# A change to a kernel

A Trainium2 kernel in raw Bass. Each change is traced through the code before it is run; then its result is given, and at the end why.

## The inputs

From the reference program:

~~~python
D_MODEL = 1024
BATCH = 1
SEQ = 128
DEPTH = 1
DEC_BATCH = 1
DEC_SEQ = 1024
PAST_LEN = 128
GRID_W = 64
H_A = 8
DK_A = 128
DV_A = 128
D_QK = H_A * DK_A
D_VA = H_A * DV_A
CHUNK = 64
CONV_K = 4
CONV_PAD_L = 2
D_B = 1024
NB_B = 8
BW_B = D_B // NB_B
LRU_C = 8.0
EPS = 1e-6
OFF_QKV = 2 * D_QK + D_VA
OFF_ZA = OFF_QKV + D_VA
OFF_XB = OFF_ZA + D_B
OFF_ZB = OFF_XB + D_B
IN_COLS = OFF_ZB + 4 * H_A
kernel_name = 'hybrid_gdn_rglru_prefix_diffusion_step'
~~~

The reference program's inputs, by name, type and shape:

~~~text
x_prompt: float32 [1, 128, 1024]
x_sample: float32 [1, 1024, 1024]
state_a_fwd: float32 [1, 1, 8, 128, 128]
state_a_bwd: float32 [1, 1, 8, 128, 128]
state_b_fwd: float32 [1, 1, 1024]
state_b_bwd: float32 [1, 1, 1024]
c: float32 [1, 1024]
c_ctx: float32 [1024]
norm_w: float32 [1, 1024]
w_mod: float32 [1, 1024, 3072]
b_mod: float32 [1, 3072]
w_in: float32 [1, 1024, 6176]
conv_a_w: float32 [1, 4, 3072]
conv_a_b: float32 [1, 3072]
a_log_fwd: float32 [1, 8]
dt_bias_fwd: float32 [1, 8]
a_log_bwd: float32 [1, 8]
dt_bias_bwd: float32 [1, 8]
onorm_a_w: float32 [1, 128]
conv_b_w: float32 [1, 4, 1024]
conv_b_b: float32 [1, 1024]
lru_wa_fwd: float32 [1, 8, 128, 128]
lru_ba_fwd: float32 [1, 1024]
lru_wx_fwd: float32 [1, 8, 128, 128]
lru_bx_fwd: float32 [1, 1024]
lru_lambda_fwd: float32 [1, 1024]
lru_wa_bwd: float32 [1, 8, 128, 128]
lru_ba_bwd: float32 [1, 1024]
lru_wx_bwd: float32 [1, 8, 128, 128]
lru_bx_bwd: float32 [1, 1024]
lru_lambda_bwd: float32 [1, 1024]
w_proj_a: float32 [1, 1024, 1024]
w_proj_b: float32 [1, 1024, 1024]
w_gate: float32 [1, 1024, 2048]
b_gate: float32 [1, 2048]
w_out: float32 [1, 1024, 1024]
final_norm_w: float32 [1024]
~~~

## The kernel

This version passes the check below. Parts that the changes do not touch are left out, as marked.

~~~python
from contextlib import ExitStack
import concourse.bass as bass
import numpy as np
from concourse import mybir
F32 = mybir.dt.float32
F32R = mybir.dt.float32r
ALU = mybir.AluOpType
ACT = mybir.ActivationFunctionType
AX = mybir.AxisListType
P = 128
D = 1024
KT = D // P
H = 8
CTX, LAT = 128, 1024
TOK = CTX + LAT
NT = TOK // P
TG = 3
NG = NT // TG
GW = TG * P
DIRS = 2
NI = NT * DIRS
# ... lines 22 to 26 left out
RAW = PAD_L + CTX + GAP + LAT + 1
CONV = RAW - GAP
# ... lines 29 to 31 left out
PA_CONV = 0
PA_NORM = 120
PB = 128
PB_LRU = PB
PB_GATE = PB + 88
# ... lines 37 to 39 left out
G_NEGCUM, G_BETA, G_EXPCUM, G_EXPREST, G_EXPALL = range(5)
GR_NEGCUM, GR_EXPCUM = range(2)
# ... lines 42 to 50 left out
class Resident:
    def __init__(self, nc, ctx):
        sb = lambda name, shape, dt=F32: ctx.enter_context(nc.sbuf_tensor(name, shape, dt))
        self.ident = sb("ident", [P, P + 1])
        self.par = sb("par", [P, 3 * P])
# ... lines 56 to 61 stand in the diff
        self.newb = sb("new_state_b_cols", [P, DIRS, H])
    def column(self, kind, h, d, t):
        return self.gates[:, kind, d, h, t:t + 1]
class Shared:
    def __init__(self, nc, ctx):
        sb = lambda name, shape, dt=F32: ctx.enter_context(nc.sbuf_tensor(name, shape, dt))
# ... lines 68 to 70 left out
        with nc.sbuf_tensor("o_w_hi4", [P, D], F32R) as self.hi4, nc.sbuf_tensor("o_w_lo4", [P, D], F32R) as self.lo4:
# ... lines 72 to 87 left out
def keep_busy(pe, out, ident, n):
    for _ in range(n):
        pe.matmul(out, ident, ident, start=True, stop=True)
# ... lines 91 to 100 left out
def gate_weights_in(sp, A, W, i):
    for k, name in enumerate(("lru_wa_fwd", "lru_wx_fwd", "lru_wa_bwd", "lru_wx_bwd")):
        sp.dma_start(W.gw[:, k, :], A[name][0, i]).then_inc(W.sems["gw_in"], 16)
def front_stage(nc, R, A, oa, rows, decay_rows, gate_rows, W):
    with ExitStack() as ctx:
# ... lines 106 to 110 left out
        B = 32
        Q = P // B
        BB = B * B
        wst, whi, wlo, dt = W.wst[:, 0], W.whi, W.wlo, W.dt
        R.gates = sb("gates", [P, 5, DIRS, H, NT])
        k2 = sb("d_k", [P, 2, CONV])
        q2 = sb("d_q", [P, CONV])
        v2 = sb("d_v", [P, CONV])
        row2 = sb("d_row2", [P, RAW])
        cb_ = sb("d_cb", [P, CONV])
        kn = sb("d_kn", [P, NT, P])
        vt = sb("d_vt", [P, NT, P])
        umat = sb("d_u", [P, NI, P])
        w1 = sb("d_w1", [P, NI, P])
        w2 = sb("d_w2", [P, NI, P])
        kq = sb("d_kq", [P, NI, P])
        with nc.sbuf_tensor("wg_hl", [P, KT, 8 * H], F32R) as wghl:
            pass
        wghi, wglo = wghl[:, :, 0:4 * H], wghl[:, :, 4 * H:8 * H]
        qg = sb("d_qg", [P, DIRS, NT, P])
# ... lines 131 to 137 stand in the diff
        tri, ones_, gfeat, dec_rows = (kqf[:, 0:512], kqf[:, 512:640], kqf[0:8 * H, 640:640 + TOK],
                                       kqf[0:HT, 640 + TOK:NI * P].rearrange("p (a c) -> p a c", a=4))
        qgf = qg[:, :, :, :].rearrange("p d t c -> p (d t c)")
        rows_in_ = qgf[:, 512:896].rearrange("p (a c) -> p a c", a=3)
        graw = qgf[:, 896:1184].rearrange("p (t n) -> p t n", t=NT)
        gam = qgf[:, 1184:1328].rearrange("p (d h t) -> p d h t", d=DIRS, h=H)
# ... lines 144 to 153 stand in the diff
        craw = sb("c_cols", [P, 2, KT])
        gain = sb("gain", [P, 2, KT])
        shift = sb("shift", [P, 2, KT])
        ss, ms, rstd = (sb(n, [P, NT]) for n in ("ss", "ms", "rstd"))
# ... lines 158 to 175 left out
        bank = [ctx.enter_context(nc.psum_tensor(f"db{i}", [P, 512], F32)) for i in range(8)]
# ... lines 177 to 185 left out
        vinv = lambda d, t: (w1, w2)[d][:, d * NT + t, :]
        einv = lambda d, t: (w2, w1)[d][:, d * NT + t, :]
        rc = (slice(0, 3 * B), slice(B, P))
        S = {n: sem("d_" + n) for n in (
            "w_in", "w_hi", "w_lo",  "proj_mm", "proj_out", "clear", "taps", "tap0", "silu", "sq_q", "ssq_mm", "ssq",
            "kt", "ssk", "kn", "ssk4", "nc", "root", "kk", "u", "bf", "bb", "bin", "uz", "x_set", "t1", "t2",
# ... lines 192 to 198 stand in the diff
        S["oa_store"], S["st_store"] = W.sems["oa_store"], W.sems["st_store"]
        w_in = A["w_in"][0].rearrange("(k p) n -> p k n", p=P)
        conv_a = A["conv_a_w"][0].rearrange("a (r p) -> (a r) p", p=P)
        row1 = lambda name: A[name][0].rearrange("(r p) -> r p", p=P)
        bcast = lambda name: A[name].broadcast_to([P, H])
        sources = [
            (0, 0, conv_a, 96), (0, 96, row1("conv_a_b"), 24), (0, 120, row1("norm_w"), KT),
            (1, 0, A["conv_b_w"][0].rearrange("a (r p) -> (a r) p", p=P), 32), (1, 32, row1("conv_b_b"), 8),
# ... lines 207 to 210 left out
            (2, 0, A["c_ctx"].rearrange("(r p) -> r p", p=P), 8), (2, 8, row1("c"), 8),
            (2, 16, A["state_b_fwd"][0, 0].rearrange("(r p) -> r p", p=P), 8),
            (2, 24, A["state_b_bwd"][0, 0].rearrange("(r p) -> r p", p=P), 8),
            (2, 32, row1("b_mod")[0:2 * KT, :], 2 * KT),
        ]
        small = [(dtb[:, 0, :], bcast("dt_bias_fwd")), (dtb[:, 1, :], bcast("dt_bias_bwd")),
# ... lines 217 to 222 stand in the diff
        PRE, PERW = 3, 4
        X1 = PRE + PERW * (H - 1) + 3
        STEPS = NT
        block_of = lambda h, c: PRE + PERW * h + (c if h < H - 1 or c < 2 else 2)
        column_of = [D, 0, 2 * D]
        for h_ in range(H):
            column_of += ([c * D + (h_ + 1) * P for c in QKV] if h_ < H - 1 else [4 * D, 5 * D]) + [3 * D + h_ * P]
        column_of.append(4 * D + P)
        def low_done(eng, j):
            h, c = divmod(j - PRE, PERW)
            if j == X1:
                eng.wait_ge(S["w_lo"], PRE + 2 * H + 1)
            elif j < PRE or c < 2 or j == 0:
                eng.wait_ge(S["w_lo"], j + 1 if j < PRE else PRE + 2 * h + c + 1)
            else:
                eng.wait_ge(S["w_lod"], 2 * h + c - 1)
        def proj_bank(gi):
            return bank[{NG: 1, NG + 1: 6, NG + 2: 7, 2 * NG: 0}.get(gi, 6 + gi % 2)]
        x_bank = lambda t, a: bank[6 - t % 2 * 2 + a]
# ... lines 242 to 249 left out
        def back_parts(level):
            return ((0, NT),) if level == 1 else ((0, 5), (5, NT))
# ... lines 252 to 258 stand in the diff
            return bank[(0, 1, 3)[n % NG]]
        def front_sync(sp):
            def load(j):
                if j:
                    low_done(sp, j - 1)
                sp.dma_start(wst[:, :, :], w_in[:, :, column_of[j]:column_of[j] + P]).then_inc(S["w_in"], 16)
            def decay_in(h):
                for d in range(DIRS):
                    src = decay_rows[GR_NEGCUM * DIRS + d, h * NT:(h + 1) * NT, :].rearrange("t p -> (t p)").unsqueeze(0)
                    sp.dma_start(dt[:, d * NT:(d + 1) * NT, :].rearrange("p t c -> p (t c)"),
                                 src.broadcast_to([P, NT * P])).then_inc(S["gr_in"], 16)
            def state_in(h):
                if h:
                    sp.wait_ge(S["ov"], h * STEPS * DIRS)
                for d, name in enumerate(("state_a_fwd", "state_a_bwd")):
                    sp.dma_start(state[:, d, :], A[name][0, 0, h]).then_inc(S["st_in"], 16)
            def store_branch(h):
                sp.wait_ge(S["fin"], (h + 1) * NF)
                sp.dma_start(oa[h * P:(h + 1) * P, :], cc).then_inc(S["oa_store"], 16)
# ... lines 278 to 308 stand in the diff
            for dst, src in consts:
                sp.dma_start(dst, src).then_inc(S["consts_in"], 16)
            load(2)
            load(3)
# ... lines 313 to 316 left out
            def gate_rows_in(ks):
                for k in ks:
                    if k == 0:
                        sp.wait_ge(S["taps"], 3 * H)
# ... lines 321 to 328 left out
            for h in range(H):
# ... lines 330 to 349 left out
                for d in (1, 0):
# ... lines 351 to 353 left out
                    src = decay_rows[GR_EXPCUM * DIRS + d, h * NT + 1:(h + 1) * NT, :].rearrange("t p -> (t p)")
                    sp.dma_start(qg[:, d, 1:NT, :].rearrange("p t c -> p (t c)"),
                                 src.unsqueeze(0).broadcast_to([P, LAT])).then_inc(S[f"eg_in{d}"], 16)
# ... lines 357 to 373 left out
                for d, name in enumerate(("new_af", "new_ab")):
                    sp.dma_start(A[name][0, 0, h], state0[:, d, :]).then_inc(S["st_store"], 16)
            low_done(sp, X1)
            sp.dma_start(W.wst[:, 0], w_in[:, :, 5 * D + P:5 * D + 2 * P]).then_inc(W.sems["w_in1"], 16)
            store_branch(H - 1)
            sp.wait_ge(S["gl_out"], 16)
        def front_gpsimd(pool):
            pool.memset(rows_in_, 0.0).then_inc(S["rows_zero"], 1)
# ... lines 382 to 384 left out
            for t in range(NT):
                pool.wait_ge(S["x_sq"], t + 1)
                pool.tensor_scalar(ms[:, t:t + 1], ss[:, t:t + 1], 1.0 / D, EPS, ALU.mult, ALU.add).then_inc(S["x_ms"], 1)
                pool.wait_ge(S["x_ms"], t + 1)
                pool.tensor_tensor(rstd[:, t:t + 1], ms[:, t:t + 1], half[:, 0, t:t + 1], ALU.pow
                                   ).then_inc(S["x_rstd"], 1)
# ... lines 391 to 394 left out
            def low(j):
                pool.wait_ge(S["w_hi"], j + 1)
                pool.tensor_tensor(wlo[:, j % 2], wst[:, :, :], whi[:, j % 2].bitcast(F32),
                                   ALU.subtract).then_inc(S["w_lo"], 1)
# ... lines 399 to 405 left out
            def set_identity(h):
# ... lines 407 to 411 left out
                pool.memset(xmat, 0.0).then_inc(S["x_set"], 1)
                pool.wait_ge(S["x_set"], 2 * h + 1)
# ... lines 414 to 426 stand in the diff
            select_decays(0)
            for h in range(H):
# ... lines 429 to 438 left out
                pool.wait_ge(S["bf"], (h + 1) * Q)
                pool.wait_ge(S["bb"], (h + 1) * Q)
# ... lines 441 to 445 left out
                pool.wait_ge(S["uz"], (h + 1) * Q)
# ... lines 447 to 471 left out
        def front_scalar(act):
            def high(j):
                act.wait_ge(S["w_in"], 16 * j + 16)
                if j >= 2:
                    act.wait_ge(S["proj_mm"], (j - 1) * NG)
                act.activation(whi[:, j % 2], wst[:, :, :], ACT.Copy).then_inc(S["w_hi"], 1)
            def evac(j, g, dst):
                gi = j * NG + g
                act.wait_ge(S["proj_mm"], gi + 1)
                for at, lo, hi in spans(g):
                    ins = act.activation(dst[:, at:at + hi - lo], proj_bank(gi)[:, lo:hi], ACT.Copy)
# ... lines 483 to 514 left out
            def first_tap(h, s):
                dst, c, src = (k2[:, h % 2, :], v2[:, :], q2[:, :])[s], QKV[s], row_of(h - 1, s)
                par = lambda a: R.par[:, PA_CONV + (a * 3 + c) * H + h:PA_CONV + (a * 3 + c) * H + h + 1]
# ... lines 518 to 525 left out
                act.activation(dst, src[:, 0:CONV], ACT.Identity, scale=par(0), bias=par(4)).then_inc(S["tap0"], 1)
            def silu(h, s):
                act.wait_ge(S["taps"], order(h, s) + 1)
                dst = (k2[:, h % 2, :], v2[:, :], q2[:, :])[s]
                act.activation(dst, dst, ACT.Silu).then_inc(S["silu"], 1)
            def silu_value(h, half):
                cs = (slice(0, HALF_ROW), slice(HALF_ROW, CONV))[half]
                act.wait_ge(S["taps"], order(h, 1) + 1)
                ins = act.activation(v2[:, cs], v2[:, cs], ACT.Silu)
                if half:
                    ins.then_inc(S["silu"], 1)
            def square_q(h):
                act.wait_ge(S["silu"], order(h, 2) + 1)
                act.activation(cb_[:, :], q2[:, :], ACT.Square).then_inc(S["sq_q"], 1)
# ... lines 540 to 544 left out
            def branch_sums(h):
# ... lines 546 to 548 left out
                for t in range(NT):
                    src = kacc[:, 0, :] if t == 0 else bank[(t - 1) // 4][:, (t - 1) % 4 * P:((t - 1) % 4 + 1) * P]
                    act.activation(cb_[:, t * P:(t + 1) * P], src, ACT.Square, accum_out=sso[:, t:t + 1]
                                   ).then_inc(S["osq"], 1)
            def branch_scale(h):
                act.wait_ge(S["ro"], h + 1)
                for t in range(NT):
                    src = kacc[:, 0, :] if t == 0 else bank[(t - 1) // 4][:, (t - 1) % 4 * P:((t - 1) % 4 + 1) * P]
                    act.activation(kacc[:, t, :], src, ACT.Copy, scale=ro[:, t:t + 1]).then_inc(S["kacc"], 1)
            def z_silu(h):
                act.wait_ge(S["proj_out"], (block_of(h, 3) + 1) * NG)
                z = row_of(h, 3)[:, PAD_L:PAD_L + CONV]
                act.activation(z, z, ACT.Silu).then_inc(S["z2"], 1)
            act.dma_start(R.ident[:, :], A["consts"][:, M_ID * P:(M_ID + 1) * P + 1]).then_inc(S["ident_in"], 16)
            act.wait_ge(S["c_done"], 1)
            act.activation(sct[:, :], craw[:, :, :].rearrange("p a k -> p (a k)"), ACT.Tanh, scale=0.5
                           ).then_inc(S["sil_c_t"], 1)
            def normalise(t):
# ... lines 567 to 597 stand in the diff
            act.wait_ge(S["clear"], 5)
            for g in range(NG):
                act.wait_ge(S["proj_mm"], g + 1)
                for at, lo, hi in spans(g):
                    ins = act.activation(row_of(-1, 0)[:, at:at + hi - lo], bank[2 + g][:, lo:hi], ACT.Copy)
                ins.then_inc(S["proj_out"], 1)
            high(2)
            evac(1, 0, row_of(-1, 2))
            act.wait_ge(S["gates_raw"], 1)
            act.activation(gu, gt, ACT.Exp, scale=-1.0).then_inc(S["act_exp"], 1)
            act.activation(ea[:, :, :], alog[:, :, :], ACT.Exp).then_inc(S["act_exp"], 1)
            act.wait_ge(S["gates_raw"], 2)
            act.activation(lu[:, :], lr[:, :], ACT.Exp, scale=-1.0).then_inc(S["act_exp"], 1)
# ... lines 611 to 613 left out
            for d in range(DIRS):
                act.activation(R.gates[:, G_BETA, d].rearrange("p h t -> p t h"),
                               graw[:, :, (2 * d + 1) * H:(2 * d + 2) * H], ACT.Tanh, scale=0.5).then_inc(S["act_th"], 1)
# ... lines 617 to 620 left out
            act.activation(flat(G_NEGCUM), bank[2][:, 0:NI * H], ACT.Copy, scale=-1.0).then_inc(S["cum_exp"], 1)
# ... lines 622 to 634 left out
            for h in range(H):
                last = h == H - 1
                for t in range(NT):
                    if t % TG == 0:
                        act.wait_ge(S["kt"], h * NG + t // TG + 1)
                    act.activation(kn[:, t, :], bank[2 + t // TG][:, t % TG * P:(t % TG + 1) * P], ACT.Square,
                                   accum_out=ssk[:, t:t + 1]).then_inc(S["ssk"], 1)
# ... lines 642 to 727 left out
                for s in range(STEPS):
# ... lines 729 to 738 left out
                    if s == 0:
                        for d in range(DIRS):
# ... lines 741 to 743 left out
                            act.activation(state0[:, d, :], bank[2 + 2 * d][:, P:2 * P], ACT.Copy).then_inc(S["st0"], 1)
                        act.wait_ge(S["ov"], (h * STEPS + 1) * DIRS)
                        act.activation(kacc[:, 0, :], bank[0][:, 0:P], ACT.Copy).then_inc(S["o0"], 1)
# ... lines 747 to 769 left out
        def front_tensor(pe):
            ident = R.ident[:, 0:P]
            ones = R.ident[:, P:P + 1]
            def project(j, g, ks=range(KT)):
# ... lines 774 to 779 left out
                ts = slice(g * GW, (g + 1) * GW)
# ... lines 781 to 785 left out
            def turned(out, src, g):
                for t in range(TG * g, TG * (g + 1)):
                    mm = pe.transpose(out[:, t % TG * P:(t % TG + 1) * P], src(t), ident)
# ... lines 789 to 791 left out
                    pe.wait_ge(S["kacc"], (h + 1) * NT)
                turned(out, lambda t: kacc[:, t, :], g).then_inc(S["ot"], 1)
# ... lines 794 to 847 stand in the diff
                    mm = pe.matmul(bank[2 + g][:, 0:GW], whi[:, 0, k, :], R.hlo[:, k, ts], start=False, stop=(k == KT - 1))
                    if k == KT - 1:
                        mm.then_inc(S["proj_mm"], 1)
                for g in range(NG):
# ... lines 852 to 857 stand in the diff
            for t in range(NT):
                mm = pe.transpose(gate_parts(t), gfeat[:, t * P:(t + 1) * P], R.ident[0:8 * H, 0:8 * H])
# ... lines 860 to 885 left out
            for h in range(H):
# ... lines 887 to 901 left out
                pe.wait_ge(S["kn"], h * NG + 1)
                gram(1, bank[2])
                pe.wait_ge(S["kn"], h * NG + 2)
                gram(2, bank[3])
                pe.wait_ge(S["kn"], h * NG + 3)
# ... lines 907 to 1065 left out
        def front_vector(dve):
# ... lines 1067 to 1071 left out
            def conv(h, s, taps):
# ... lines 1073 to 1075 left out
                for a in taps:
# ... lines 1077 to 1081 left out
                    else:
                        ins = dve.scalar_tensor_tensor(out=dst, in0=src[:, a:a + CONV], scalar=par(a),
# ... lines 1084 to 1088 left out
            def value_tap(h, a, half):
                par = R.par[:, PA_CONV + (a * 3 + QKV[1]) * H + h:PA_CONV + (a * 3 + QKV[1]) * H + h + 1]
# ... lines 1091 to 1095 left out
                ins = dve.scalar_tensor_tensor(out=v2[:, c0:c1], in0=row_of(h - 1, 1)[:, a + c0:a + c1], scalar=par,
# ... lines 1097 to 1099 left out
                elif half:
                    ins.then_inc(S["taps"], 1)
            def lru_tap(a):
                par = lambda at: R.par[:, PB_LRU + at * H:PB_LRU + at * H + 1]
                if a == 0:
                    dve.wait_ge(S["proj_out"], (block_of(H - 1, 0) + 1) * NG)
                    dve.wait_ge(S["kqt"], H * NG * DIRS)
                    ins = dve.tensor_scalar(W.xc, rows[:, 0, 0:CONV], par(0), par(4), ALU.mult, ALU.add)
                else:
                    dve.wait_ge(S["tap_x"], a)
                    ins = dve.scalar_tensor_tensor(out=W.xc, in0=rows[:, 0, a:a + CONV], scalar=par(a), in1=W.xc,
                                                   op0=ALU.mult, op1=ALU.add)
                ins.then_inc(S["tap_x" if a < TAPS - 1 else "xtaps"], 1)
# ... lines 1113 to 1117 left out
            def branch_out(h, g):
                dve.wait_ge(S["z2"], h + 1)
# ... lines 1120 to 1124 left out
            def low(j):
                dve.wait_ge(S["w_hi"], j + 1)
                dve.tensor_tensor(wlo[:, j % 2], wst[:, :, :], whi[:, j % 2].bitcast(F32),
                                  ALU.subtract).then_inc(S["w_lod"], 1)
            dve.wait_ge(S["c_t"], 1)
            dve.tensor_copy(craw[:, :, :].rearrange("p a k -> p (a k)"), bank[4][:, 0:2 * KT]).then_inc(S["c_done"], 1)
            dve.wait_ge(S["sil_c_t"], 1)
            dve.wait_ge(S["c_done"], 1)
# ... lines 1133 to 1136 left out
            xt = R.xt
            for t in range(NT):
                dve.wait_ge(S["x_t"], t + 1)
                for half_ in range(2):
                    ins = dve.tensor_copy(xt[:, 4 * half_:4 * half_ + 4, t * P:(t + 1) * P], v3(x_bank(t, half_)[:, :]))
                ins.then_inc(S["x_e"], 1)
            dve.wait_ge(S["rows_t"], 1)
            dve.tensor_copy(R.par[:, :], bank[4][:, 0:3 * P]).then_inc(S["par_done"], 1)
            dve.wait_ge(S["par_done"], 1)
            dve.tensor_scalar(R.par[:, PB + 40:PB + 72], R.par[:, PB + 40:PB + 72], 0.5, None, ALU.mult)
            dve.tensor_scalar(R.par[:, B_SCALE:B_SCALE + KT], R.par[:, B_SCALE:B_SCALE + KT], 1.0, None, ALU.add)
            link(dve.tensor_scalar(R.par[:, PB_GATE:PB_GATE + 16], R.par[:, PB_GATE:PB_GATE + 16], 0.5, None,
# ... lines 1149 to 1188 stand in the diff
            dve.tensor_copy(graw[:, 0:NT - 1, :], parts[:, :, 0:4 * H])
            link(dve.tensor_copy(graw[:, NT - 1, :], bank[5][:, 0:4 * H]))
            dve.tensor_tensor(graw[:, 0:NT - 1, :], graw[:, 0:NT - 1, :], parts[:, :, 4 * H:8 * H], ALU.add)
# ... lines 1192 to 1195 left out
            for d in range(DIRS):
                ins = dve.tensor_tensor(gx[:, :, d, :], graw[:, :, 2 * d * H:(2 * d + 1) * H],
# ... lines 1198 to 1221 left out
            for d in range(DIRS):
                ins = dve.tensor_tensor(gam[:, d], sp_[:, :, d, :].rearrange("p t h -> p h t"),
                                        ea[:, d, :].unsqueeze(2).broadcast_to([P, H, NT]), ALU.mult)
            ins.then_inc(S["gates_raw"], 1)
# ... lines 1226 to 1376 left out
def tail_stage(nc, R, A, oa, ob, gb, gate_rows, rows, W, F, x1_out):
    with ExitStack() as ctx:
# ... lines 1379 to 1385 left out
        with nc.sbuf_tensor("l_tg", [P, 4, CONV], F32) as tg:
# ... lines 1387 to 1390 left out
        with ExitStack() as early:
            eb = lambda name, shape, dt=F32R: early.enter_context(nc.sbuf_tensor(name, shape, dt))
# ... lines 1393 to 1395 left out
        with ExitStack() as early:
            eb = lambda name, shape: early.enter_context(nc.sbuf_tensor(name, shape, F32))
            a = eb("l_a", [P, DIRS, CONV])
            th = eb("l_th", [P, DIRS, CONV])
            z2 = eb("l_z2", [P, TOK])
# ... lines 1401 to 1407 left out
        ss = sb("o_ss", [P, 2])
# ... lines 1409 to 1412 left out
        bank = [ctx.enter_context(nc.psum_tensor(f"mb{i}", [P, 512], F32)) for i in range(8)]
# ... lines 1414 to 1420 left out
        HALF = D // 2
# ... lines 1422 to 1425 left out
        S = {n: sem("t_" + n) for n in (
            "mm", "xz_out", "gate", "gate_t", "fold", "nb", "scaled", "gb_out0", "gb_out1", "o_in0", "o_in1", "o_in2",
# ... lines 1428 to 1435 stand in the diff
            "tile": ("wg_lo", 1), "mix": ("g_mm", 1), "mix_hi": ("g_row", NG), "mix_lo": ("g_t", 1),
            "gate_in": ("c_in", 32), "half": ("g_copy", 1), "y_end": ("act_exp", 3), "ss_end": ("dve_w", 2),
            "fin_end": ("act_ln", 2), "store_end": ("consts_in", 32), "y": ("act_th", DIRS), "ss": ("gates_raw", 3),
# ... lines 1439 to 1443 left out
        w_in = A["w_in"][0].rearrange("(k p) n -> p k n", p=P)
# ... lines 1445 to 1488 left out
        par = lambda at, i: R.par[:, PB_LRU + at * H + i:PB_LRU + at * H + i + 1]
# ... lines 1490 to 1501 left out
            def load(j):
                if j >= 2:
                    sp.wait_ge(S["w_lo"], was["w_lo"] + j - 1)
                sp.dma_start(wst[:, slot(j), :, :], source(stream[j])).then_inc(S[f"w_in{j % 2}"], 16)
# ... lines 1506 to 1614 left out
                    pool.tensor_tensor(ss[:, c], ss_end[:, 0:1], ss_end[:, 1:2], ALU.add).then_inc(S["ss"], 1)
# ... lines 1616 to 1622 left out
            def high(item):
                j = place[item]
                act.wait_ge(S[f"w_in{j % 2}"], 16 * (j // 2 + 1))
                if item == 1:
                    act.wait_ge(S["x1_mm"], 1)
                elif 2 <= item < NB:
                    act.wait_ge(S["mm"], (item - 1) * NG)
                elif item == NB:
                    act.wait_ge(S["store"], was["store"] + 16 * H)
                    act.wait_ge(S["gb_out0"], 16 * KT // 2)
                    act.wait_ge(S["gb_out1"], 16 * KT // 2)
                elif item >= NB + KT - 2:
                    act.wait_ge(S["mm"], (item - KT + 1) * NG)
                act.activation(whi_of(item), wst[:, slot(j)], ACT.Copy).then_inc(S["w_hi"], 1)
# ... lines 1637 to 1870 left out
                dve.tensor_tensor(gwl[:, :, :], gw[:, :, :], gwh[:, :, :].bitcast(F32), ALU.subtract).then_inc(S["gw_lo"], 1)
# ... lines 1872 to 1992 left out
def build(nc, A):
# ... lines 1994 to 1996 left out
    decay_rows = nc.dram_tensor("decay_rows", (2 * DIRS, HT, P), F32, kind="Internal").ap()
    gate_rows = nc.dram_tensor("gate_rows", (2, D), F32, kind="Internal").ap()
    with ExitStack() as ctx:
        R = Resident(nc, ctx)
        rows = ctx.enter_context(nc.sbuf_tensor("padded_rows", [P, 2, RAW], F32))
        W = Shared(nc, ctx)
# ... lines 2003 to 2050 left out
~~~

## The check

Each version is built for the chip and then run in the instruction-level simulator with its race detector on. The run must end, and the outputs must be finite and agree with the reference within bounds. A version can fail by a data race, a semaphore race, a deadlock, NaN or inf, wrong values, a read of memory that it has not written, or a refusal by the build. The simulator fills memory that was never written with NaN and refuses most reads of bytes that still belong to an earlier tile. The race detector takes semaphore waits and drains, with what follows from them, as order. Queue order serves between TensorE's matmuls and transposes, except in the row-tile case below; on another engine it does not order a compute instruction's write after an earlier compute instruction's read, whatever the distance. It also counts as data races, when nothing orders them, two engines on one PSUM bank and 32-partition quadrant, reads included; two matmuls from different row tiles of one tiling mode into one bank and quadrant; and two Pool instructions in which different Q7 cores both read or both write the same 16 partitions, the cores being counted from each operand's start partition. A wait on an engine's compute instruction covers its earlier compute instructions. Most reads of SBUF or PSUM bytes last written under another tensor's name are refused, padding included.

## Change 1, to the kernel above

~~~diff
--- before.py
+++ after.py
@@ -56,6 +56,8 @@
         with nc.sbuf_tensor("xt", [P, KT, TOK], F32) as self.xt:
             pass
         self.hhi = sb("h_hi", [P, KT, TOK], F32R)
+        with nc.sbuf_tensor("x_rows", [P, NT, D], F32) as self.xin:
+            pass
         self.hlo = sb("h_lo", [P, KT, TOK], F32R)
         self.gates = None
         self.rate = sb("lru_rate", [P, 2, DIRS, H])
@@ -131,7 +133,6 @@
         flat_of = lambda v: v[:, :, :].rearrange("p t c -> p (t c)")
         hf = flat_of(umat).rearrange("p (a c) -> p a c", a=2)
         xsq = hf[:, 0, 0:D]
-        x = (flat_of(w1)[:, 0:D], flat_of(w1)[:, D:2 * D], flat_of(w2)[:, 0:D], flat_of(w2)[:, D:2 * D])
         xn = (flat_of(dt)[:, 0:D], flat_of(dt)[:, D:2 * D])
         kqf = flat_of(kq)
         wg = kqf[:, 640 + TOK:896 + TOK].rearrange("p (k n) -> p k n", k=KT)
@@ -144,10 +145,13 @@
         gx = qgf[:, 1328:1472].rearrange("p (t d h) -> p t d h", t=NT, d=DIRS)
         gu, gw, gl, gr, gt = (qgf[:, 1472 + 144 * i:1616 + 144 * i] for i in range(5))
         temp = W.wst[:, 1].rearrange("p k n -> p (k n)")
-        wmod = (flat_of(kn)[:, 0:D], flat_of(vt)[:, 0:D], temp[:, 0:D], cb_[:, 0:D])
+        wmod = (flat_of(w1)[:, 0:D], flat_of(w1)[:, D:2 * D], flat_of(w2)[:, 0:D], flat_of(w2)[:, D:2 * D],
+                flat_of(kn)[:, 0:D], flat_of(vt)[:, 0:D], temp[:, 0:D], cb_[:, 0:D],
+                q2[:, 0:D], k2[:, 0, 0:D], k2[:, 1, 0:D], v2[:, 0:D], kqf[:, 640:640 + D],
+                flat_of(kn)[:, 0:D], flat_of(vt)[:, 0:D], cb_[:, 0:D])
         wlast = (k2[:, 0, 0:D], v2[:, 0:D], cb_[:, 0:D])
         NL = len(wlast)
-        modrow = k2[0:2, :, :].rearrange("p a c -> p (a c)")
+        modrow = row2[:, 200:712].rearrange("p (a c) -> p a c", a=2)
         crow = v2[0:2 * KT, 0:P]
         sc = sb("silu_c", [P, 2, KT])
         sct = sb("silu_c_tanh", [P, 2 * KT])
@@ -192,7 +196,7 @@
             "w1d", "w1p", "w2c", "w2p", "w_lod", "tz", "vt_mm", "vt", "kq_mm", "kqt", "mt", "mt_out", "it", "it_out", "eg_in0", "eg_in1",
             "qg", "gr_in", "dsel", "dexp", "st_in", "p1", "vnu", "p2", "vk", "vn", "p3", "st", "st0", "ov",
             "consts_in", "rows_in", "small_in", "rows_zero", "c_in", "c_t", "c_done", "sil_c_t", "silu_c", "ident_in", "wm0", "wm1",
-            "wm2", "wm3", "x0", "x1", "x2", "x3", "wg_in", "mod_row2", "rows_t", "par_done", "mod_k", "mod_row", "mod_t", "mod", "x_sq", "x_ms", "x_rstd", "x_n", "x_t",
+            "wm2", "wm3", "x0", "x1", "x2", "x3", "wg_in", "h_fa", "rows_t", "par_done", "mod_k", "mod_row", "mod_t", "mod", "x_sq", "x_ms", "x_rstd", "x_n", "x_t",
             "x_e", "wg_hi", "wg_lo", "h_f", "h_hi", "h_lo", "g_mm", "g_row", "g_t", "g_copy", "act_exp", "dve_w", "act_ln",
             "act_th", "gates_raw", "beta", "cum_mm", "cum_exp", "dec_t", "dec_copy", "dec_out", "gl_in0", "gl_in1", "gl_in2", "gl_mm",
             "gl_bias", "gl_row", "gl_out", "o0", "osq", "osum", "ro", "kacc", "z2", "ot", "fin", "own", "tap_x", "xtaps", "vtap", "it_dve", "w1c")}
@@ -217,6 +221,7 @@
                  (alog[:, 0, :], bcast("a_log_fwd")), (alog[:, 1, :], bcast("a_log_bwd"))]
         consts = [(tri, A["consts"][:, 0:M_ID * P]), (ones_, A["consts"][:, M_ONE * P:NM * P])]
         NW, NX = 4, 4
+        NOWN = 13
         B_SHIFT, B_SCALE = PC + 32, PC + 40
         order = lambda h, s: 3 * h + ((0, 2, 1)[s] if h == 0 else s)
         QKV = (1, 2, 0)
@@ -252,7 +257,9 @@
         def mod_rows(i):
             return slice(i * B, i * B + 2)
         def mod_bank(half_):
-            return bank[(5, 1)[half_]]
+            return bank[(2, 0)[half_]]
+        def rows_done(k, g=NG - 1):
+            return k + (NG - 1) * ((k + 3) // 4) + (g + 1 if k % 4 == 0 else 1)
         def gate_parts(t):
             return bank[0][:, t * 8 * H:(t + 1) * 8 * H] if t < NT - 1 else bank[5][:, 0:8 * H]
         def mt_bank(n):
@@ -278,31 +285,44 @@
             def x_load(t):
                 src = A["x_prompt"][0] if t == 0 else A["x_sample"][0, (t - 1) * P:t * P, :]
                 if t >= NX:
-                    sp.wait_ge(S["x_n"], t - NX + 1)
-                sp.dma_start(x[t % NX], src).then_inc(S[f"x{t % NX}"], 16)
+                    sp.wait_ge(S[f"x{t % NX}"], 16 * (t // NX))
+                sp.dma_start(R.xin[:, t, :], src).then_inc(S[f"x{t % NX}"], 16)
             def mod_load(n):
+                half_, k = divmod(n, KT)
                 if n >= NW:
-                    sp.wait_ge(S["mod_k"], n - NW + 1)
-                sp.dma_start(wmod[n % NW], A["w_mod"][0, n // 2 * P:(n // 2 + 1) * P, n % 2 * D:(n % 2 + 1) * D]
+                    sp.wait_ge(S[f"wm{n % NW}"], 16 * (n // NW))
+                if n >= NOWN:
+                    sp.wait_ge(S["mod_k"], KT)
+                src = A["w_mod"][0, k * P:(k + 1) * P, 0:2 * D].rearrange("p (a c) -> p a c", a=2)
+                sp.dma_start(wmod[n].rearrange("p (a c) -> p a c", a=2), src[:, :, half_ * 512:(half_ + 1) * 512]
                              ).then_inc(S[f"wm{n % NW}"], 16)
+            def small_rows_in(part):
+                for c, r, src, n in sources[part * 9:(part + 1) * 9]:
+                    sp.dma_start(rows_in_[r:r + n, c, :], src).then_inc(S["rows_in"], 16)
             for a, src in enumerate((A["c_ctx"], A["c"][0])):
                 sp.dma_start(crow[a * KT:(a + 1) * KT, :], src.rearrange("(k p) -> k p", p=P)).then_inc(S["c_in"], 16)
             x_load(0)
             x_load(1)
+            mod_load(0)
+            x_load(2)
+            x_load(3)
+            mod_load(1)
             sp.wait_ge(S["rows_zero"], 1)
-            for t in range(KT):
-                mod_load(2 * t)
-                mod_load(2 * t + 1)
-                for n in range(2 * t + 2, min(2 * t + 4, NT)):
-                    x_load(n)
-                if t in (1, 2):
-                    for c, r, src, n in sources[(t - 1) * 9:t * 9]:
-                        sp.dma_start(rows_in_[r:r + n, c, :], src).then_inc(S["rows_in"], 16)
-                elif t == 3:
-                    load(0)
-                elif t == 4:
-                    sp.dma_start(wg, A["w_in"][0, :, 6 * D:6 * D + 4 * H].rearrange("(k p) n -> p k n", p=P)
-                                 ).then_inc(S["wg_in"], 16)
+            small_rows_in(0)
+            x_load(4)
+            x_load(5)
+            mod_load(2)
+            small_rows_in(1)
+            x_load(6)
+            x_load(7)
+            mod_load(3)
+            x_load(8)
+            load(0)
+            mod_load(4)
+            sp.dma_start(wg, A["w_in"][0, :, 6 * D:6 * D + 4 * H].rearrange("(k p) n -> p k n", p=P)
+                         ).then_inc(S["wg_in"], 16)
+            for n in range(5, 2 * KT):
+                mod_load(n)
             load(1)
             for dst, src in small:
                 sp.dma_start(dst, src).then_inc(S["small_in"], 16)
@@ -414,13 +434,12 @@
                 pool.memset(xmat[:, 0:BB:B + 1], 1.0).then_inc(S["x_set"], 1)
             def clear_tail(h):
                 pool.memset(temp[:, 0:BB].rearrange("p (b n) -> p b n", n=B)[:, :, NI:B], 0.0).then_inc(S["tz"], 1)
-            low(0)
-            pool.wait_ge(S["x_t"], NT)
+            pool.wait_ge(S["mod_k"], 4)
             pool.memset(w1[:, :, :], 0.0).then_inc(S["clear"], 1)
             pool.memset(w2[:, :, :], 0.0).then_inc(S["clear"], 1)
-            pool.wait_ge(S["mod_k"], 2 * KT)
+            low(0)
+            pool.wait_ge(S["mod_k"], KT)
             clear_tail(0)
-            pool.wait_ge(S["h_lo"], 5)
             low(1)
             low(2)
             low(3)
@@ -567,31 +586,46 @@
                 act.wait_ge(S["x_rstd"], t + 1)
                 if t >= 2:
                     act.wait_ge(S["x_t"], t - 1)
-                act.activation(xn[t % 2], x[t % NX], ACT.Copy, scale=rstd[:, t:t + 1]).then_inc(S["x_n"], 1)
+                act.activation(xn[t % 2], R.xin[:, t, :], ACT.Copy, scale=rstd[:, t:t + 1]).then_inc(S["x_n"], 1)
             for t in range(NT):
                 act.wait_ge(S[f"x{t % NX}"], 16 * (t // NX + 1))
                 if t:
                     act.wait_ge(S["x_sq"], t)
-                act.activation(xsq, x[t % NX], ACT.Square, accum_out=ss[:, t:t + 1]).then_inc(S["x_sq"], 1)
+                act.activation(xsq, R.xin[:, t, :], ACT.Square, accum_out=ss[:, t:t + 1]).then_inc(S["x_sq"], 1)
                 if t:
                     normalise(t - 1)
             normalise(NT - 1)
             high(0)
             act.wait_ge(S["wg_in"], 16)
             act.activation(wghi, wg, ACT.Copy).then_inc(S["wg_hi"], 1)
-            act.wait_ge(S["mod_k"], 2 * KT)
-            for i in (2, 3):
-                act.activation(modrow[:, i * 512:(i + 1) * 512], bank[i][mod_rows(i), :], ACT.Copy).then_inc(S["mod_row2"], 1)
             act.wait_ge(S["x_sq"], NT)
-            for g in range(NG):
-                act.wait_ge(S["h_f"], g + 1)
-                act.activation(R.hhi[:, 0, g * GW:(g + 1) * GW], hf[:, 0, g * GW:(g + 1) * GW], ACT.Copy
-                               ).then_inc(S["h_hi"], 1)
-            for k in range(1, KT):
-                act.wait_ge(S["h_f"], NG + k)
-                act.activation(R.hhi[:, k, :], hf[:, k % 2, :], ACT.Copy).then_inc(S["h_hi"], 1)
-                if k == 1:
-                    high(1)
+            def high_rows(k):
+                if k % 4:
+                    act.wait_ge(S["h_f"], rows_done(k))
+                    act.activation(R.hhi[:, k, :], hf[:, k % 2, :], ACT.Copy).then_inc(S["h_hi"], 1)
+                    return
+                for g in range(NG):
+                    ts = slice(g * GW, (g + 1) * GW)
+                    act.wait_ge(S["h_f"], rows_done(k, g))
+                    act.activation(R.hhi[:, k, ts], hf[:, k % 2, ts], ACT.Copy).then_inc(S["h_hi"], 1)
+            def latent_rows(k):
+                if k >= 2:
+                    act.wait_ge(S["h_lo"], k - 1)
+                act.activation(hf[:, k % 2, CTX:TOK], R.xt[:, k, CTX:TOK], ACT.Identity, scale=gain[:, 1, k:k + 1],
+                               bias=shift[:, 1, k:k + 1]).then_inc(S["h_fa"], 1)
+            high_rows(0)
+            latent_rows(1)
+            act.wait_ge(S["h_fa"], 1)
+            high_rows(1)
+            high_rows(2)
+            high_rows(3)
+            high_rows(4)
+            latent_rows(5)
+            act.wait_ge(S["h_fa"], 2)
+            high_rows(5)
+            high_rows(6)
+            high(1)
+            high_rows(7)
             for g in range(NG):
                 act.wait_ge(S["g_mm"], 1)
                 act.activation(gfeat[:, g * GW:(g + 1) * GW], bank[5 + g][0:8 * H, 0:GW], ACT.Copy).then_inc(S["g_row"], 1)
@@ -794,54 +828,42 @@
             pe.wait_ge(S["ident_in"], 16)
             pe.wait_ge(S["c_in"], 32)
             pe.transpose(bank[4][:, 0:2 * KT], crow, R.ident[0:2 * KT, 0:2 * KT]).then_inc(S["c_t"], 1)
-            keep_busy(pe, bank[7][:, 0:P], ident, 9)
+            for half_ in range(2):
+                for j in range(2):
+                    keep_busy(pe, bank[half_][:, j * P:(j + 1) * P], ident, 2)
             pe.wait_ge(S["silu_c"], 1)
-            for t in range(KT):
-                for n in range(2 * t, 2 * t + 2):
-                    pe.wait_ge(S[f"wm{n % NW}"], 16 * (n // NW + 1))
-                    for m in range(2):
-                        i = n % 2 * 2 + m
-                        mm = pe.matmul(bank[i][mod_rows(i), :], sc[:, :, t], wmod[n % NW][:, m * 512:(m + 1) * 512],
-                                       start=(t == 0), stop=(t == KT - 1))
-                    mm.then_inc(S["mod_k"], 1)
-                if t == 6:
-                    pe.wait_ge(S["rows_in"], 16 * len(sources))
-                    pe.wait_ge(S["x_e"], NT - 1)
-                    pe.wait_ge(S["c_done"], 1)
-                    for j in range(3):
-                        mm = pe.transpose(bank[4][:, j * P:(j + 1) * P], rows_in_[:, j, :], ident)
-                    mm.then_inc(S["rows_t"], 1)
-                for n in range(2 * t, min(2 * t + 2, NT)):
-                    if n >= 2:
-                        pe.wait_ge(S["x_e"], n - 1)
-                    pe.wait_ge(S["x_n"], n + 1)
-                    for k in range(KT):
-                        mm = pe.transpose(x_bank(n, k // 4)[:, (k % 4) * P:(k % 4 + 1) * P],
-                                          xn[n % 2][:, k * P:(k + 1) * P], ident)
-                    mm.then_inc(S["x_t"], 1)
-            pe.wait_ge(S["par_done"], 1)
-            keep_busy(pe, bank[4][:, 3 * P:4 * P], ident, 4)
-            for half_ in range(2):
+            def idle(n):
+                keep_busy(pe, bank[3][:, 0:P], ident, n)
+            def modulate(n):
+                half_, k = divmod(n, KT)
+                pe.wait_ge(S[f"wm{n % NW}"], 16 * (n // NW + 1))
+                for i in range(Q):
+                    mm = pe.matmul(bank[half_][mod_rows(i), 0:256], sc[:, :, k], wmod[n][:, i * 256:(i + 1) * 256],
+                                   start=(k == 0), stop=(k == KT - 1))
+                mm.then_inc(S["mod_k"], 1)
+            def turn_x(n):
+                if n >= 2:
+                    pe.wait_ge(S["x_e"], n - 1)
+                pe.wait_ge(S["x_n"], n + 1)
+                for k in range(KT):
+                    mm = pe.transpose(x_bank(n, k // 4)[:, (k % 4) * P:(k % 4 + 1) * P],
+                                      xn[n % 2][:, k * P:(k + 1) * P], ident)
+                mm.then_inc(S["x_t"], 1)
+            def turn_columns(half_):
                 pe.wait_ge(S["mod_row"], half_ + 1)
-                pe.wait_ge(S["mod_row2"], half_ + 1)
-                for i in (*range(4 * half_, 4 * half_ + 4), *range(KT + 4 * half_, KT + 4 * half_ + 4)):
-                    mm = pe.transpose(mod_bank(half_)[:, 2 * i:2 * i + 2], modrow[:, i * P:(i + 1) * P], R.ident[0:2, 0:2])
+                for j in range(2):
+                    mm = pe.transpose(mod_bank(half_)[:, j * P:(j + 1) * P], modrow[:, half_, j * P:(j + 1) * P], ident)
                 mm.then_inc(S["mod_t"], 1)
-            keep_busy(pe, bank[0][:, 0:P], ident, 3)
-            pe.wait_ge(S["x_e"], NT)
-            pe.wait_ge(S["mod"], 2)
-            pe.wait_ge(S["par_done"], 1)
-            low_done(pe, 0)
-            pe.wait_ge(S["wg_lo"], 1)
-            for k in range(KT):
+            def first_high(k):
                 for g in range(NG):
-                    pe.wait_ge(S["h_hi"], g + 1 if k == 0 else NG + k)
+                    pe.wait_ge(S["h_hi"], rows_done(k, g))
                     ts = slice(g * GW, (g + 1) * GW)
                     pe.matmul(bank[2 + g][:, 0:GW], whi[:, 0, k, :], R.hhi[:, k, ts], start=(k == 0), stop=False)
                     pe.matmul(bank[2 + g][:, 0:GW], wlo[:, 0, k, :], R.hhi[:, k, ts], start=False, stop=False)
                 for g in range(NG):
                     ts = slice(g * GW, (g + 1) * GW)
                     pe.matmul(bank[5 + g][0:8 * H, 0:GW], wghl[:, k, :], R.hhi[:, k, ts], start=(k == 0), stop=False)
+            def first_low(k):
                 pe.wait_ge(S["h_lo"], k + 1)
                 for g in range(NG):
                     ts = slice(g * GW, (g + 1) * GW)
@@ -852,6 +874,64 @@
                     ts = slice(g * GW, (g + 1) * GW)
                     mm = pe.matmul(bank[5 + g][0:8 * H, 0:GW], wghl[:, k, :], R.hlo[:, k, ts], start=False,
                                    stop=(k == KT - 1))
+                return mm
+            modulate(0)
+            idle(4)
+            turn_x(0)
+            turn_x(1)
+            modulate(1)
+            idle(4)
+            turn_x(2)
+            turn_x(3)
+            idle(4)
+            modulate(2)
+            idle(4)
+            turn_x(4)
+            turn_x(5)
+            idle(4)
+            modulate(3)
+            idle(4)
+            turn_x(6)
+            turn_x(7)
+            modulate(4)
+            idle(4)
+            turn_x(8)
+            modulate(5)
+            idle(4)
+            pe.wait_ge(S["rows_in"], 16 * len(sources))
+            pe.wait_ge(S["x_e"], NT - 1)
+            pe.wait_ge(S["c_done"], 1)
+            for j in range(3):
+                mm = pe.transpose(bank[4][:, j * P:(j + 1) * P], rows_in_[:, j, :], ident)
+            mm.then_inc(S["rows_t"], 1)
+            modulate(6)
+            idle(6)
+            modulate(7)
+            idle(2)
+            turn_columns(0)
+            idle(4)
+            low_done(pe, 0)
+            pe.wait_ge(S["wg_lo"], 1)
+            first_high(0)
+            first_low(0)
+            modulate(8)
+            modulate(9)
+            modulate(10)
+            first_high(1)
+            first_low(1)
+            modulate(11)
+            modulate(12)
+            modulate(13)
+            first_high(2)
+            first_low(2)
+            modulate(14)
+            modulate(15)
+            first_high(3)
+            turn_columns(1)
+            first_low(3)
+            for k in range(4, KT):
+                first_high(k)
+                mm = first_low(k)
             mm.then_inc(S["g_mm"], 1)
             project(1, 0)
             pe.wait_ge(S["g_row"], NG)
@@ -1149,40 +1229,53 @@
                                    ALU.mult))
             dve.wait_ge(S["wg_hi"], 1)
             dve.tensor_tensor(wglo, wg, wghi.bitcast(F32), ALU.subtract).then_inc(S["wg_lo"], 1)
-            dve.wait_ge(S["mod_k"], 2 * KT)
-            for i in range(2):
-                dve.tensor_copy(modrow[:, i * 512:(i + 1) * 512], bank[i][mod_rows(i), :]).then_inc(S["mod_row"], 1)
             def gain_and_shift(half_):
                 k0, k1 = 4 * half_, 4 * half_ + 4
-                per_k = lambda v: v[:, :, k0:k1].rearrange("p a k -> p k a")
-                par_k = lambda at: R.par[:, at + k0:at + k1].unsqueeze(2).broadcast_to([P, 4, 2])
-                mod_of = lambda i: mod_bank(half_)[:, 2 * (KT * i + k0):2 * (KT * i + k1)].rearrange("p (k a) -> p k a", a=2)
+                dve.wait_ge(S["mod_k"], (half_ + 1) * KT)
+                dve.tensor_copy(modrow[:, half_, :], bank[half_][:, 0:256]).then_inc(S["mod_row"], 1)
+                per_k = lambda v: v[:, :, k0:k1].rearrange("p a (i j) -> p i j a", j=2)
+                par_k = lambda at: R.par[:, at + k0:at + k1].rearrange("p (i j) -> p i j", j=2).unsqueeze(3).broadcast_to(
+                    [P, 2, 2, 2])
+                turned_ = mod_bank(half_)[:, 0:256].rearrange("p (j i r) -> p i j r", j=2, r=B)
                 dve.wait_ge(S["mod_t"], half_ + 1)
-                dve.tensor_tensor(per_k(gain), mod_of(1), par_k(B_SCALE), ALU.add).then_inc(S["mod"], 1)
-                dve.tensor_tensor(per_k(shift), mod_of(0), par_k(B_SHIFT), ALU.add).then_inc(S["mod"], 1)
+                dve.tensor_tensor(per_k(gain), turned_[:, 2:4, :, 0:2], par_k(B_SCALE), ALU.add).then_inc(S["mod"], 1)
+                dve.tensor_tensor(per_k(shift), turned_[:, 0:2, :, 0:2], par_k(B_SHIFT), ALU.add).then_inc(S["mod"], 1)
                 dve.wait_ge(S["mod"], 2 * half_ + 2)
                 link(dve.tensor_tensor(per_k(gain), per_k(gain), par_k(PA_NORM), ALU.mult))
-            gain_and_shift(0)
-            dve.wait_ge(S["x_e"], NT)
-            dve.wait_ge(S["x_sq"], NT)
+            def context_rows(k):
+                if k >= 2:
+                    dve.wait_ge(S["h_lo"], k - 1)
+                return dve.tensor_scalar(hf[:, k % 2, 0:CTX], xt[:, k, 0:CTX], gain[:, 0, k:k + 1], shift[:, 0, k:k + 1],
+                                         ALU.mult, ALU.add)
+            def latent_rows(k, ts):
+                return dve.tensor_scalar(hf[:, k % 2, ts], xt[:, k, ts], gain[:, 1, k:k + 1], shift[:, 1, k:k + 1],
+                                         ALU.mult, ALU.add)
+            def rows_by_groups(k):
+                context_rows(k)
+                latent_rows(k, slice(CTX, GW)).then_inc(S["h_f"], 1)
+                for g in range(1, NG):
+                    latent_rows(k, slice(g * GW, (g + 1) * GW)).then_inc(S["h_f"], 1)
             def low_rows(k):
-                dve.wait_ge(S["h_hi"], NG + k)
+                dve.wait_ge(S["h_hi"], rows_done(k))
                 dve.tensor_tensor(R.hlo[:, k, :], hf[:, k % 2, :], R.hhi[:, k, :].bitcast(F32), ALU.subtract
                                   ).then_inc(S["h_lo"], 1)
-            for g in range(NG):
-                for a, ts in (((0, slice(0, CTX)), (1, slice(CTX, GW))) if g == 0 else ((1, slice(g * GW, (g + 1) * GW)),)):
-                    ins = dve.tensor_scalar(hf[:, 0, ts], xt[:, 0, ts], gain[:, a, 0:1], shift[:, a, 0:1], ALU.mult, ALU.add)
-                ins.then_inc(S["h_f"], 1)
-            gain_and_shift(1)
-            for k in range(1, KT):
-                if k >= 2:
-                    dve.wait_ge(S["h_lo"], k - 1)
-                for a, ts in ((0, slice(0, CTX)), (1, slice(CTX, TOK))):
-                    ins = dve.tensor_scalar(hf[:, k % 2, ts], xt[:, k, ts], gain[:, a, k:k + 1], shift[:, a, k:k + 1],
-                                            ALU.mult, ALU.add)
-                ins.then_inc(S["h_f"], 1)
-                low_rows(k - 1)
-            low_rows(KT - 1)
+            def whole_rows(k):
+                context_rows(k)
+                latent_rows(k, slice(CTX, TOK)).then_inc(S["h_f"], 1)
+            for half_ in range(2):
+                k = 4 * half_
+                gain_and_shift(half_)
+                if half_ == 0:
+                    dve.wait_ge(S["x_e"], NT)
+                    dve.wait_ge(S["x_sq"], NT)
+                rows_by_groups(k)
+                context_rows(k + 1).then_inc(S["h_f"], 1)
+                low_rows(k)
+                whole_rows(k + 2)
+                low_rows(k + 1)
+                whole_rows(k + 3)
+                low_rows(k + 2)
+                low_rows(k + 3)
             conv(0, 0, range(TAPS))
             dve.wait_ge(S["g_t"], 1)
             parts = bank[0][:, :].rearrange("p (t n) -> p t n", n=8 * H)
@@ -1428,8 +1521,8 @@
             "x_in0", "x_in1", "store0", "store1", "x1_mm", "gate_mm", "o_mm", "own", "fin")}
         reused = {
             "w_hi": ("x_sq", NT), "w_lo": ("x_ms", NT), "xc_hi": ("x_rstd", NT), "xc_lo": ("x_n", NT),
-            "gw_hi": ("x_t", NT), "gw_lo": ("x_e", NT), "taps": ("h_f", KT + 2), "z_t": ("h_hi", KT + 2),
-            "z2": ("h_lo", KT), "a": ("mod_k", 2 * KT), "th": ("mod_row", 2), "a2": ("mod_row2", 2),
+            "gw_hi": ("x_t", NT), "gw_lo": ("x_e", NT), "taps": ("h_f", KT + 4), "z_t": ("h_hi", KT + 4),
+            "z2": ("h_lo", KT), "a": ("mod_k", 2 * KT), "th": ("mod_row", 2), "a2": ("h_fa", 2),
             "m": ("mod_t", 2), "root": ("mod", 4), "p": ("rows_t", 1), "b": ("par_done", 1), "scan": ("c_t", 1),
             "states": ("c_done", 1), "out": ("sil_c_t", 1), "store": ("ident_in", 16), "nb_t": ("silu_c", 1),
             "nb_out": ("wg_in", 16), "gb_in": ("dec_out", 16), "o_hi": ("rows_zero", 1), "o_lo": ("wg_hi", 1),
~~~

### Trace

1. Hunks in order.
   - Resident: `x_rows` [P,9,1024] is allocated and released, then `hlo` follows.
   - front_stage: `x` is removed, `wmod` grows to 16 views, and `modrow` becomes `row2[:, 200:712]`.
   - Semaphores: `mod_row2` out, `h_fa` in.
   - `NOWN = 13`. `mod_bank` becomes banks 2 and 0. `rows_done` is new.
   - SP: `x_load` and `mod_load` wait on their own DMA semaphores, and the load order is new.
   - Pool: the `w1`/`w2` memsets wait for `mod_k` 4, `clear_tail(0)` for 8, and the `h_lo` wait is gone.
   - ACT: reads `R.xin`; `high_rows` and `latent_rows` are new.
   - PE: warm-up on banks 0 and 1, then modulation in four quadrants, interleaved with the projection.
   - DVE: `gain_and_shift`, then rows split with ACT.
   - Tail: reused semaphore totals.

2. `x_rows` and `hlo`. Both take 9*1024*4 = 8*1152*4 = 36864 bytes, so `x_rows` fits under `hlo`. The first `hlo` write is `low_rows(0)`, after DVE waited for `x_e` NT and `x_sq` NT. `x_e` 9 follows `x_t` 9, which follows `x_n` 9, the last ACT read of `R.xin`. `hlo` is then read only where `low_rows` wrote it under its own name. This is ordered.

3. Values of `rows_done`. k=0 gives 1,2,3; k=1,2,3 give 4,5,6; k=4 gives 7,8,9; k=5,6,7 give 10,11,12. DVE increments `h_f` 3+1+1+1 times per half, 12 in all, in k order. ACT increments `h_hi` with the same counts. The tail entries `KT + 4` = 12 agree. `h_fa` is incremented by `latent_rows(1)` and `latent_rows(5)`, total 2, matching `"a2": ("h_fa", 2)`. `mod_row` still ends at 2 and `mod` at 4.

4. Modulation layout. `wmod[n]` holds column a*512+c from source column a*D+half*512+c. Quadrant i takes columns 256i to 256i+255, so i=0,1 is shift and i=2,3 is scale. The transpose puts row 32i+r of piece j at column 128j+32i+r, and `"p (j i r) -> p i j r"` reads exactly that. The k within the half is 2i+j, matching `(i j)`. Each operand has three free dimensions and at most one tensor comes from PSUM. Values come out right.

5. Unwritten PSUM. `tensor_copy(modrow[:, half_, :], bank[half_][:, 0:256])` reads all 128 partitions, while `modulate` writes only two per quadrant. The warm-up wrote columns 0:128 and 128:256 of banks 0 and 1 on every partition. `start` clears bits, not data, as the Trainium skill's PSUM page says, and its region is the bank by written quadrants, so the four quadrant groups do not disturb each other. The contents are finite.

6. Bank sharing. DVE reads bank 0 after `mod_k` 8, and PE next writes bank 0 in `turn_columns(1)`, after `mod_row` 2. Bank 2 is read by gain and shift before `h_f` 1, hence before `h_hi` 1, which `first_high(0)` waits for. Bank 1 is read after `mod_k` 16 with no later PE write among the printed lines of this phase. `idle` touches bank 3 only, before `first_high(0)`. No conflict here.

7. ACT and DVE on `hf`. `latent_rows(1)` on ACT follows `high_rows(0)`, whose `h_f` waits cover gain and shift. For k=5, ACT waits `h_lo` 4, so `low_rows(3)` has read `hf[:, 1]`. `low_rows(5)` waits `h_hi` 10, which follows ACT's latent write, and `high_rows(5)` waits `h_f` 10 and `h_fa` 2. Closed.

8. Deadlock. SP blocks first on compute at `mod_load(13)`, for `mod_k` 8; loads 0 to 7 are already issued. PE reaches `modulate(7)` given the nine x tiles. DVE needs `wg_hi`, and the `wg` load precedes `mod_load(5)`. `load(1)` needs `low(0)`, which needs `mod_k` 4. `turn_columns(1)` needs `mod_k` 16, passed by `modulate(15)` just before. DVE reaches `gain_and_shift(1)` after `low_rows(3)`, needing only `h_hi` 6. No cycle.

9. Reuse inside `wmod`. Entries are 0,1 `w1`; 2,3 `w2`; 4 `kn`; 5 `vt`; 6 `temp`; 7 `cb_`; 8 `q2`; 9,10 `k2`; 11 `v2`; 12 `kqf[640:1664]`; 13 `kn`; 14 `vt`; 15 `cb_`. Loads 13 to 15 wait `mod_k` 8, covering tiles 4, 5 and 7. The Pool memset of `w1`, `w2` waits 4, covering 0 to 3. `temp` is cleared after 8, covering 6. Entry 12 ends at 1664, below `wg` at 1792.

10. Does another view lie on these tiles? `crow = v2[0:2 * KT, 0:P]` lies on partitions 0 to 15, columns 0 to 127 of `v2`, and entry 11 is `v2[:, 0:D]`. The overlap is 16 partitions by 512 bytes. `crow` is written by the two `c_in` DMAs and read by `pe.transpose(bank[4][:, 0:2 * KT], crow, ...)`, which increments `c_t`. Does SP wait for `c_t` or anything after it before `mod_load(11)`?

11. SP's waits up to that point:
    - `x_load(4..8)` wait `x0..x3`, x DMA completions alone.
    - `rows_zero` 1 comes from Pool's first printed instruction, a memset with no wait before it in the function.
    - `load(0)` skips `low_done` because j is 0.
    - `mod_load(4..11)` wait `wm` semaphores; n=11 waits `wm3` >= 32, meaning loads 3 and 7 landed.
    - `if n >= NOWN` is false for 11.

    None is raised by PE, DVE or ACT compute. SP never waits `c_in` either.

12. The removed block held `sp.wait_ge(S["mod_k"], n - NW + 1)`, which from n=4 required `modulate` on PE, itself behind `silu_c`, hence behind `c_t`. With that gone, load 11 has no path from the transpose. PE's read of `crow` waits `ident_in` and `c_in`, not this load. So the DMA write of `v2` is unordered after both the PE read and the earlier `c_in` writes. Issue from the same SP queue does not by itself order the writes: the skill's DMA page says two DMAs on one queue are not ordered in their writes, and points to the completion semaphore.

13. Would timing hide it? Several megabytes precede load 11, so the values would likely be right in practice. The detector takes waits as order, not distance, and finds none here. `row2[:, 200:712]` is clear of this; the helper `row_of` is left out, but its first projected rows come behind `proj_mm`, after both transposes.

14. Weighing. Layout, counts, banks and progress hold. The `crow` overlap with `wmod[11]` lacks any edge on every schedule, so a data race in SBUF on `v2` is the expected first failure.

Verdict before the run: it fails with a data race (chance of passing: 5 in 100).

### Result

The version failed with a data race.

~~~text
RaceCondition: Single-core race (core 0)
WRITE(d_v) without proper synchronization with prior op READ(d_v) which is PE instruction #1, but this WRITE is only synchronized with PE instructions through #0. The current op is SDMA packets on HWDGE queue of SP (qSPDynamicHW) engines 0,1,2,3,4,5,6,7,8,9,10,11,12,13,14,15 (#42 on engine 0).
Prior Instruction I-4220 :  PE Matmult wait:S[d_c_in]>=32 out=[dt.float32@db4_set:[[512, 128], [1, 16]]] in=[dt.float32@ident_set:[[129, 16], [1, 16]], dt.float32@d_v_set:[[1155, 16], [1, 128]]] start_tensor_calc=True stop_tensor_calc=True is_transpose=True tile_size=(32, 128) tile_position=(0, 0)  update:S[d_c_t]++1
Current Instruction I-108 :  SP DMACopy wait:S[d_wm3]>=32 out=[dt.float32@d_v_set:[[1155, 128], [512, 2], [1, 512]]] in=[dt.float32@in_w_mod_set+1180160:[[3072, 128], [1024, 2], [1, 512]]] queue=qSPDynamicHW mode=Copy oob_is_err=True cce_op=AluOpType.bypass single_packet=False ant_dge_precooked=True  update:S[d_wm3]+=16
~~~

## Trying a fix

Steps 10 to 12 found it: READ(d_v), I-4220, is the `crow` transpose raising `d_c_t`; WRITE(d_v), I-108, waiting `d_wm3` >= 32, is `mod_load(11)`. A repair needs SP to wait for `c_t` before that load, which also covers the `c_in` writes. No other printed view repeats it.

~~~diff
--- before.py
+++ after.py
@@ -292,4 +292,6 @@
                 if n >= NW:
                     sp.wait_ge(S[f"wm{n % NW}"], 16 * (n // NW))
+                if n == 11:
+                    sp.wait_ge(S["c_t"], 1)
                 if n >= NOWN:
                     sp.wait_ge(S["mod_k"], KT)
~~~

`c_t` 1 follows the PE read of `crow`, which itself follows both `c_in` DMAs, so load 11 becomes ordered after all three. The transpose needs only `ident_in` and `c_in`, never a modulation load, so no cycle arises, and no count or size changes. The tail reuse of `c_t` starts from the same total. The remaining risk is a second race among left-out users of `q2`, `k2`, `v2` or `row2`, which this first one could hide. Chance of passing: 86 in 100.

The patched version passed the check.

The run confirms that the race is gone and that no other fault was behind it for the checker; the patched version was not run on a chip. The wait cures the fault. It gives up a little freedom: loads 11 and 12 now stay behind the transpose, as loads 13 to 15 already did through `mod_k`. "A repair needs SP to wait" is too strong: entry 11 could also be `v2[:, P:P + D]`, ending at column 1152 of 1155 and clear of `crow` (not run).

## Why change 1 failed

The rule is the checker's, that waits make order. The Trainium skill's architecture overview supports it for the chip: the engines run in parallel and synchronize only through semaphores. Before the change `v2` held no `wmod` view, and each load from n = 4 waited for `mod_k`. A chip could transpose weights instead of `c`; the many loads in front make that unlikely (not run).

The trace in hindsight. The forecast was right, by the real cause, and steps 10 to 12 decided it.

Step 8 is false in "SP blocks first on compute at `mod_load(13)`": SP's first wait on a compute engine is `sp.wait_ge(S["rows_zero"], 1)`, before `small_rows_in(0)`, as step 11 itself lists. The absence of a deadlock is unaffected.

Step 6 passes over a later write of bank 1: the printed `project(1, 0)` has `gi` = `NG`, which `proj_bank` maps to bank 1. It is ordered, since `turn_columns(1)` has by then waited for `mod_row` 2, which the read of bank 1 raises.

Step 12's second pair, load 11 against the `c_in` writes, is not named by the message and is not supported for the chip. An increment lands only after every earlier write of its SDMA engine, the 8-partition `c_in` DMAs run on the lowest eight engines, and loads 3 and 7, for which load 11 waits, run on all 16. The added wait orders this pair too, since the transpose itself waits for `c_in` 32.

The patched version, which keeps all the rest of the change, settles the doubts of steps 2 to 9 for the checker. Step 13 leaned on the left-out `row_of`.

To carry over. When a change turns tiles not yet in use into extra load buffers and replaces waits on the consumer by waits on earlier loads, list every other view of each tile and find, for each load, what orders it after that view's last reads and writes.
